# A change to a kernel

A Trainium2 kernel in Tile for eight cores. Each change is traced through the code before it is run; then its result is given, and at the end why.

## The inputs

From the reference program:

~~~python
D_MODEL = 1024
BATCH = 1
SEQ = 1024
DEPTH = 2
CTX_LEN = 256
GRID_W = 64
D_MIX = D_MODEL
NORM_EPS = 1e-6
A_WIDTH = D_MIX // 4
A_GROUPS = 4
A_CHUNK = 128
A_LN_EPS = 1e-5
B_HEADS = 4
B_HEAD_DIM = D_MIX // 16
B_WIDTH = B_HEADS * 2 * B_HEAD_DIM
B_QBLOCK = 128
ROPE_THETA = 10000.0
C_HEADS = 4
C_HEAD_DIM = D_MIX // 16
C_WIDTH = C_HEADS * C_HEAD_DIM
C_CONV = 5
C_CHUNK = 64
IN_SPLITS = [A_WIDTH] * 3 + [B_WIDTH] * 4 + [C_WIDTH] * 4 + [C_HEADS] * 4
D_IN = sum(IN_SPLITS)
IN_OFFSETS = [int(o) for o in np.cumsum(IN_SPLITS)[:-1]]
kernel_name = 'hybrid_gmlp_diffattn_gdn_prefix_block'
_drawn_inputs = setup_float32
def setup_float32(seed: int = 0) -> dict:
    key = jax.random.key(0)
    ks = jax.random.split(key, 20)
    f32 = jnp.float32
    nrm = lambda k, s: jax.random.normal(k, s, dtype=f32)
    dt = jnp.exp(jax.random.uniform(ks[17], (DEPTH, 2, C_HEADS), dtype=f32,
                                    minval=math.log(1e-3), maxval=math.log(1e-1)))
    return {
        'x': nrm(ks[0], (BATCH, SEQ, D_MODEL)),
        'c': nrm(ks[1], (BATCH, D_MODEL)),
        'ctx': nrm(ks[2], (BATCH, CTX_LEN, D_MODEL)),
        'c_ctx': nrm(ks[3], (D_MODEL,)),
        'w_ada': nrm(ks[4], (DEPTH, D_MODEL, 3 * D_MODEL)) * (0.5 * D_MODEL ** -0.5),
        'b_ada': nrm(ks[5], (DEPTH, 3 * D_MODEL)) * 0.02,
        'norm_w': 1.0 + 0.02 * nrm(ks[6], (DEPTH, D_MODEL)),
        'w_in': nrm(ks[7], (DEPTH, D_MODEL, D_IN)) * D_MODEL ** -0.5,
        'w_out': nrm(ks[8], (DEPTH, D_MIX, D_MODEL)) * D_MIX ** -0.5,
        'a_ln_w': 1.0 + 0.02 * nrm(ks[9], (DEPTH, A_WIDTH)),
        'a_ws': nrm(ks[10], (DEPTH, A_GROUPS, A_CHUNK, A_CHUNK)) * A_CHUNK ** -0.5,
        'a_bs': 1.0 + 0.02 * nrm(ks[11], (DEPTH, A_GROUPS, A_CHUNK)),
        'b_lam': nrm(ks[12], (DEPTH, 4, B_HEAD_DIM)) * 0.1,
        'b_subln_w': 1.0 + 0.02 * nrm(ks[13], (DEPTH, 2 * B_HEAD_DIM)),
        'c_conv_w': nrm(ks[14], (DEPTH, C_CONV, 3 * C_WIDTH)) * C_CONV ** -0.5,
        'c_a_log': jnp.log(jax.random.uniform(ks[15], (DEPTH, 2, C_HEADS), dtype=f32, minval=1.0, maxval=16.0)),
        'c_dt_bias': dt + jnp.log(-jnp.expm1(-dt)),
        'c_norm_w': 1.0 + 0.02 * nrm(ks[16], (DEPTH, C_HEAD_DIM)),
        'final_norm_w': 1.0 + 0.02 * nrm(ks[18], (D_MODEL,)),
    }
def setup_float32(seed=0):
    import zlib
    import numpy as np
    out = dict(_drawn_inputs(seed))
    spreads = {}
    factors = {'ctx': 2.696,
     'norm_w': 6.181,
     'a_ln_w': 8.0,
     'a_bs': 8.0,
     'b_lam': 8.0,
     'b_subln_w': 64.0,
     'c_a_log': 3.483,
     'c_norm_w': 64.0,
     'final_norm_w': 8.364,
     'c_dt_bias': 2.696}
    for name, (base, spread) in spreads.items():
        noise = np.random.default_rng([zlib.crc32(name.encode()), seed]).standard_normal(out[name].shape)
        drawn = base * np.exp(spread * noise) if base else spread * noise
        out[name] = __import__('jax').numpy.asarray(drawn.astype(out[name].dtype))
    for name, factor in factors.items():
        out[name] = (out[name] * factor).astype(out[name].dtype)
    return out
def setup_inputs():
    return {k: jnp.asarray(v).astype(jnp.bfloat16) for k, v in setup_float32(0).items()}
~~~

## The kernel

This version passes the check below. Parts that the changes do not touch are left out, as marked.

~~~python
import math
import numpy as np
import concourse.bass as bass
from concourse import mybir
from concourse.replica_groups import CoreAddress, get_dma_mask_from_physical, logical_to_physical_core_id
dt = mybir.dt
A = mybir.AluOpType
F = mybir.ActivationFunctionType
X = mybir.AxisListType.X
F32, F16, BF = dt.float32, dt.float16, dt.bfloat16
AXES = ("core_a", "core_b", "hbm")
G8 = [list(range(8))]
YS = 64.0
NT = 10
GRP = [(0, 4), (4, 8), (8, 10)]
FB, FC, FY = 482, 320, 192
W32, W16 = 398, 1042
def input_shard_spec():
    return {
        "x": (None, AXES, None),
        "w_ada": (None, None, AXES),
        "b_ada": (None, AXES),
    }
# ... lines 24 to 41 left out
    same = (n_[:, None] // 16) == (n_[None, :] // 16)
# ... lines 43 to 65 left out
def kernel(tc, ins, outs):
# ... lines 67 to 70 left out
    V, S, P, PE, SY = nc.vector, nc.scalar, nc.gpsimd, nc.tensor, nc.sync
    def mm(o, l, r, start=True, stop=True, **k):
        return PE.matmul(o, lhsT=l, rhs=r, start=start, stop=stop, **k)
    def tt(e, o, a, b, op):
        return e.tensor_tensor(out=o, in0=a, in1=b, op=op)
    def ts(e, o, a, s1, s2, op0, op1):
        return e.tensor_scalar(out=o, in0=a, scalar1=s1, scalar2=s2, op0=op0, op1=op1)
    def stt(e, o, a, s, b, op0, op1):
        return e.scalar_tensor_tensor(out=o, in0=a, scalar=s, in1=b, op0=op0, op1=op1)
    def after(inst, prev):
        info = mybir.DependencyInfo(mybir.DependencyClass.NoSync, mybir.DependencyReason.DATA)
        tc.add_manual_dep(inst.ins, prev.ins.name, info, reason="engine order")
        return inst
    def follow(inst, prev):
        info = mybir.DependencyInfo(mybir.DependencyClass.Sync, mybir.DependencyReason.DATA)
        tc.add_manual_dep(inst.ins, prev.ins.name, info, reason="engine order")
    def bc(ap, ax, shape):
        return ap.unsqueeze(ax).to_broadcast(shape)
    with tc.sbuf_pool(name="cst", bufs=1) as cst, tc.sbuf_pool(name="wk", bufs=1) as wk, \
            tc.sbuf_pool(name="wk2", bufs=2) as wk2, \
            tc.psum_pool(name="pc", bufs=3) as pcp, tc.psum_pool(name="pd", bufs=1) as pdp, tc.psum_pool(name="pb", bufs=2) as pbp:
        with tc.block(schedule_with_timeline_sim=True):
            def cp(shape=(128, 512), dtype=F32):
                return pcp.tile(list(shape), dtype, name="cps", tag="c")
            def dp(shape=(128, 512), dtype=F32):
                return pdp.tile(list(shape), dtype, name="dps", tag="d")
            def bp():
                return pbp.tile([128, 1024], F32, name="bps", tag="b")
            rows = cst.tile([16, 128], BF, name="rows")
            rowd = cst.tile([22, 128], BF, name="rowd")
            rowb = cst.tile([8, 128], BF, name="rowb")
            xs = [wk.tile([128, 1024], BF, name="x0", tag="fo"), wk.tile([32, 1024], BF, name="x1", tag="kn"), wk.tile([128, 1024], BF, name="x2", tag="gtrC")]
            ids = cst.tile([128, 128], F16, name="ids")
            wada = wk.tile([128, 8, 384], BF, name="wada", tag="sq")
            stg = wk.tile([128, 8, 784], BF, name="stg", tag="stg")
            wi0 = ins["w_in"][0].rearrange("(k p) c -> p k c", p=128)
            t16 = cst.tile([128, W16], F16, name="t16")
            t32 = cst.tile([128, W32], F32, name="t32")
            aldt = cst.tile([128, 4], BF, name="aldt")
            ET = mybir.EngineType
# ... lines 111 to 129 left out
            idb = cst.tile([128, 128], BF, name="idb")
            V.tensor_copy(idb[:], id16)
            def gate_on(t_, src):
                V.tensor_copy(t_, src)
            def load_stg(l, gate=None):
                wi = ins["w_in"][l].rearrange("(k p) c -> p k c", p=128)
                t_ = wk.tile([128, 8, 784], BF, name="stg", tag="stg")
                if gate is not None and l == 1:
                    gate_on(t_[0:1, 0, 0:1], gate)
                    gate_on(t_[0:1, 0, 768:769], gate)
                SY.dma_start(out=t_[:, 0:4, 0:768], in_=wi[:, 0:4, 2816:3584])
                SY.dma_start(out=t_[:, :, 768:784], in_=wi[:, :, 3840:3856])
                return t_
            def load_stg2(l, t_, gate):
                wi = ins["w_in"][l].rearrange("(k p) c -> p k c", p=128)
                gate_on(t_[0:1, 4, 0:1], gate)
                SY.dma_start(out=t_[:, 4:8, 0:768], in_=wi[:, 4:8, 2816:3584])
            def load_wb(l, gate=None):
                wi = ins["w_in"][l].rearrange("(k p) c -> p k c", p=128)
                t_ = wk.tile([128, 8, 1536], BF, name="WB", tag="WB")
                for a, b in ((0, 512), (512, 1024), (1024, 1536)):
                    if gate is not None:
                        gate_on(t_[0:1, 0, a:a + 1], gate)
                    SY.dma_start(out=t_[:, :, a:b], in_=wi[:, :, 768 + a:768 + b])
                return t_
            def load_wz(l, gates):
                wi = ins["w_in"][l].rearrange("(k p) c -> p k c", p=128)
                t_ = wk.tile([128, 8, 1536], BF, name="WZ", tag="WZ")
                load_wz2(l, t_, gates)
                return t_
            def load_wz2(l, t_, gates):
                wi = ins["w_in"][l].rearrange("(k p) c -> p k c", p=128)
                for (a, b, o_), gate in zip(((0, 768, 0), (2304, 2816, 768), (3584, 3840, 1280)), gates):
                    if gate is not None:
                        gate_on(t_[0:1, 0, o_:o_ + 1], gate)
                        SY.dma_start(out=t_[:, :, o_:o_ + b - a], in_=wi[:, :, a:b])
            def load_wo(l, gate=None):
                t_ = wk.tile([128, 8, 1024], BF, name="Wo", tag="Wo")
                if gate is not None:
                    gate_on(t_[0:1, 0, 0:1], gate)
                SY.dma_start(out=t_[:], in_=ins["w_out"][l].rearrange("(k p) c -> p k c", p=128))
                return t_
            cs = t32[:, 0:256].rearrange("p (a b) -> p a b", b=128)
            id32, pcs = t32[:, 256:384], t32[:, 384:398]
            mhalf = cst.tile([128, 20], F32, name="mhalf")
            V.memset(mhalf[:], -0.5)
            onesb = cst.tile([128, 1], BF, name="onesb")
            V.memset(onesb[:], 1.0)
            eps = cst.tile([128, 2], F32, name="eps")
            V.memset(eps[:], 1e-6)
            ones16 = cst.tile([128, 128], F16, name="ones16")
            V.memset(ones16[:], 1.0)
            def rsqrt_(o, i, n, w):
                tt(P, o, i, mhalf[0:n, 0:w], A.pow)
            I32 = dt.int32
            ada = [cst.tile([128, 24, 2], F32, name="ada%d" % l) for l in range(2)]
            snds = []
            def ada_layer(l, wt, mid=None):
# ... lines 188 to 191 left out
                snd = cst.tile([128, 3, 2], F32, name="adas%d" % l)
                snds.append(snd)
                tt(V, snd[:], ps[:, 0:6].rearrange("p (a b) -> p a b", b=2), bc(vec[:, 32 + 3 * l:35 + 3 * l], 2, [128, 3, 2]), A.add)
                with tc.collective(replica_groups=G8, shared_outs=[ada[l][:]], sems=1) as cc:
                    (s,) = cc.sems
                    n = cc.remote_dma_broadcast_einops(ada[l][:].rearrange("p (r j) v -> p r (j v)", j=3), snd[:].rearrange("p j v -> p (j v)"), remote_sem=s, repeat="R p f -> S p R f")
                    cc.wait_inc(s, n, acquire=[ada[l][:]])
                if mid is not None:
                    mid()
                sc = cst.tile([128, 2, 8], F32, name="sc%d" % l)
                ga = cst.tile([128, 2, 8], F32, name="ga%d" % l)
# ... lines 203 to 205 left out
            def gates(l):
                for v in range(2):
                    ts(V, adas[l][2][:, v], ada[l][:, 16:24, v], YS, None, A.mult, A.bypass)
            vec = cst.tile([128, 48], F32, name="vec")
            cact = cst.tile([128, 2, 8], F16, name="cact")
            adas = [None, None]
            hT = wk.tile([128, 8, 288], F16, name="hT", tag="hT")
            with tc.manual_schedule(engines={ET.DVE, ET.PE, ET.Activation, ET.SP}):
                ssx = cst.tile([128, 4], F32, name="ssx")
                rsx = cst.tile([128, 4], F32, name="rsx")
                junk = wk.tile([128, 1024], BF, name="junk", tag="x2")
                th0 = cst.tile([128, 16], F32, name="th0")
                sil = cst.tile([128, 16], F32, name="sil")
# ... lines 219 to 225 left out
                def xsq(i, n):
                    S.activation(junk[0:n], xs[i][:], F.Square, accum_out=ssx[0:n, i:i + 1])
                    ts(V, ssx[0:n, i:i + 1], ssx[0:n, i:i + 1], 1.0 / 1024, 1e-6, A.mult, A.add)
                    rsqrt_(rsx[0:n, i:i + 1], ssx[0:n, i:i + 1], n, 1)
                def xnt(i, n):
                    xn = wk.tile([n, 1024], F16, name="xn%d" % i, tag=("Dob", "R", "kz")[i])
                    ts(V, xn[:], xs[i][:], rsx[0:n, i:i + 1], None, A.mult, A.bypass)
                    ps = cp((128, 1024), F16)
                    for k in range(8):
                        PE.transpose(ps[:, k * n:(k + 1) * n], xn[:, k * 128:(k + 1) * 128], id16[0:n, 0:n])
                    xns[i] = xn
                    tps[i] = ps[:, 0:8 * n].rearrange("p (k n) -> p k n", n=n)
# ... lines 238 to 242 left out
                def mid():
                    for a, b in ((1, 2), (2, 4)):
                        gate_on(stg[0:1, a, 0:1], snds[0][0:1, 0, 0:1])
                        SY.dma_start(out=stg[:, a:b, 0:768], in_=wi0[:, a:b, 2816:3584])
                    SY.dma_start(out=t32[:], in_=tab32[bass.ds(pid, 1)][0])
                    SY.dma_start(out=stg[:, 4:6, 0:768], in_=wi0[:, 4:6, 2816:3584])
                    SY.dma_start(out=stg[:, 6:8, 0:768], in_=wi0[:, 6:8, 2816:3584])
                    xsq(1, 32)
                    xnt(1, 32)
# ... lines 252 to 260 left out
                crow = cst.tile([20, 128], BF, name="crow")
# ... lines 262 to 271 left out
                nA = cst.tile([128, 2], F32, name="nA")
                dtb = cst.tile([128, 2], F32, name="dtb")
# ... lines 274 to 277 left out
                WB = wk.tile([128, 8, 1536], BF, name="WB", tag="WB")
                wb0 = SY.dma_start(out=WB[:, :, 0:256], in_=wi0[:, :, 768:1024])
            dqks = []
            xT = wk.tile([128, 8, 160], BF, name="xT", tag="xT0")
            wsT = cst.tile([128, 2, 4, 128], BF, name="wsT")
            wsTc = cst.tile([128, 4, 32], BF, name="wsTc")
            nlam = cst.tile([128, 2], F32, name="nlam")
            wz = cst.tile([128, 2, 6], F32, name="wz")
            law = cst.tile([128, 4], F32, name="law")
            bsf = cst.tile([128, 2, 2, 128], BF, name="bsf")
            bscf = cst.tile([128, 2, 32], F32, name="bscf")
            lin = [0.8 - 0.6 * math.exp(-0.3 * l) for l in range(2)]
            def consts_b():
                lmf = wk.tile([128, 2, 2, 64], F32, name="lmf", tag="qd")
                tt(V, lmf[:], lamr[:, :, 0:4:2, :], lamr[:, :, 1:4:2, :], A.mult)
                lms = cst.tile([128, 4], F32, name="lms")
                V.tensor_reduce(out=lms[:], in_=lmf[:].rearrange("p a b c -> p (a b) c"), axis=X, op=A.add)
                lme = cst.tile([128, 4], F32, name="lme")
                S.activation(lme[:], lms[:], F.Exp)
                ts(V, law[:], vec[:, 38:42], 0.5 / YS, None, A.mult, A.bypass)
                for l in range(2):
                    tt(V, nlam[:, l:l + 1], lme[:, 2 * l + 1:2 * l + 2], lme[:, 2 * l:2 * l + 1], A.subtract)
                    ts(V, nlam[:, l:l + 1], nlam[:, l:l + 1], -lin[l], None, A.add, A.bypass)
                    ts(V, nlam[:, l:l + 1], nlam[:, l:l + 1], pcs[:, 13:14], pcs[:, 12:13], A.mult, A.add)
                    ts(V, wz[:, l, 0:4], vec[:, 42 + l:43 + l].to_broadcast([128, 4]), 0.5 * (1.0 - lin[l]) / YS, None, A.mult, A.bypass)
                    ts(V, wz[:, l, 4:6], vec[:, 44 + l:45 + l].to_broadcast([128, 2]), 0.5 / YS, None, A.mult, A.bypass)
                ts(V, bsf[:], bsb[:], 0.5 / YS, None, A.mult, A.bypass)
                ts(V, bscf[:], bsc[:], 0.5 / YS, None, A.mult, A.bypass)
                pt = cp((128, 1024), BF)
                for l in range(2):
                    for g in range(4):
                        PE.transpose(pt[:, (l * 4 + g) * 128:(l * 4 + g + 1) * 128], wsr[:, l, g, :], idb[:])
                S.copy(wsT[:].rearrange("p l g i -> p (l g i)"), pt[:])
                pt = cp((128, 1024), BF)
                for g in range(4):
                    PE.transpose(pt[:, g * 32:(g + 1) * 32], wsrc[:, g, :], idb[0:32, 0:32])
                S.copy(wsTc[:].rearrange("p g i -> p (g i)"), pt[:, 0:128])
                for i, n, o0 in ((0, 128, 0), (1, 32, 128)):
                    ps = cp((128, 1024), BF)
                    for k in range(8):
                        PE.transpose(ps[:, k * n:(k + 1) * n], xs[i][:, k * 128:(k + 1) * 128], idb[0:n, 0:n])
                    S.copy(xT[:, :, o0:o0 + n], ps[:, 0:8 * n].rearrange("p (k n) -> p k n", n=n))
            def consts():
                pt = cp((128, 1024), BF)
                PE.transpose(pt[:, 0:20], crow[:], idb[0:20, 0:20])
                PE.transpose(pt[:, 32:40], rowb[:], idb[0:8, 0:8])
                V.tensor_copy(vec[:, 38:46], pt[:, 32:40])
                cw = cst.tile([128, 20], F32, name="cw")
                V.tensor_copy(cw[:], pt[:, 0:20])
                for l in range(2):
                    dqk = wk.tile([128, 5, 128], F16, name="dqk", tag="dqk%d" % l)
                    dv_ = wk.tile([64, 5, 64], F16, name="dv_", tag="dv%d" % l)
                    for j in range(5):
                        ts(V, dqk[:, j], id16, cw[:, l * 5 + j:l * 5 + j + 1], None, A.mult, A.bypass)
                        ts(V, dv_[:, j], ids[0:64, 0:64], cw[0:64, 10 + l * 5 + j:11 + l * 5 + j], None, A.mult, A.bypass)
                    dqks.append((dqk, dv_))
                gates(0)
            pe_d = PE.snap(PE.partition_id() % 2)
            dv_d = V.snap(V.partition_id() % 2)
            def scan_c(d, p):
                return d * (1 - 2 * p) + p if p < 2 else d * (11 - 2 * p) + p
            pe_c = [PE.snap(scan_c(pe_d, p) * 64) for p in range(NT)]
            dv_c = [V.snap(scan_c(dv_d, p) * 64) for p in range(NT)]
            pe_s = [PE.snap(scan_c(pe_d, p) * 64 - 128) if p > 1 else pe_c[p] for p in range(NT)]
            dv_s = [V.snap(scan_c(dv_d, p) * 64 - 128) if p > 1 else dv_c[p] for p in range(NT)]
            SEP = lambda l: l == 0
            for l in range(2):
                TOKS = [(0, 128)] + ([(128, 32)] if l == 0 else [])
                sC = wk.tile([128, 8, FC], F16, name="sC", tag="sq")
                V.memset(sC[64:128, 0:8:2, 160:320], 0.0)
                psg = cp()
                for k in range(8):
                    mm(psg[64:80, 0:160], stg[:, k, 768:784], hT[:, k, 0:160], k == 0, k == 7)
                gx = wk.tile([128, 4, 160], F32, name="gx", tag="thz")
                gxa, gez, gsp = [gx[g80, i_] for i_ in range(3)]
                gq = wk.tile([128, 160], F16, name="gq", tag="rr")
# ... lines 354 to 361 left out
                for k in range(8):
                    for t in range(2):
                        for z in range(3):
                            m_ = mm(cps_[t][:, z * 160:(z + 1) * 160], stg[:, k, z * 256 + t * 128:z * 256 + (t + 1) * 128], hT[:, k, 0:160], k == 0 and z == 0, k == 7 and z == 2)
                            if k or z:
                                after(m_, prev[t])
# ... lines 368 to 375 left out
                if l == 0:
# ... lines 377 to 379 left out
                    wsr = wk.tile([128, 2, 4, 128], BF, name="wsr", tag="GT")
                    wb0 = after(SY.dma_start(out=wsr[:], in_=ins["a_ws"][:, :, :, :].rearrange("l g i j -> i l g j")), wb0)
                    wsrc = wk.tile([32, 4, 128], BF, name="wsrc", tag="AT")
                    wb0 = after(SY.dma_start(out=wsrc[:], in_=ins["a_ws"][0, :, bass.ds((pid % 4) * 32, 32), :].rearrange("g i j -> i g j")), wb0)
                    bsb = wk.tile([128, 2, 2, 128], BF, name="bsb", tag="UW")
                    bsc = wk.tile([128, 2, 32], BF, name="bsc", tag="Sa")
# ... lines 386 to 390 left out
                    lamr = wk.tile([128, 2, 4, 64], BF, name="lamr", tag="kd")
                    wb0 = after(SY.dma_start(out=lamr[:], in_=ins["b_lam"][:, :, :].partition_broadcast(128)), wb0)
                rC = wk.tile([128, 8, FC], F16, name="rC", tag="gtrC")
                with tc.collective(replica_groups=G8, shared_outs=[rC[:]], sems=1) as cc:
                    (s,) = cc.sems
                    n = cc.remote_dma_broadcast_einops(rC[:], sC[:], remote_sem=s, rearrange="R p S f -> S p R f")
                    cc.wait_inc(s, n, acquire=[rC[:]])
                if l == 0:
                    xsq(2, 128)
                    xnt(2, 128)
                    for k in range(8):
                        S.activation(hT[:, k, 160:288], tps[2][:, k], F.Identity, scale=sc[:, 1, k:k + 1], bias=sh[1][:, k:k + 1])
                    consts()
                dqk, dv_ = dqks[l]
                sB = wk.tile([128, 8, FB], F16, name="sB", tag="sB")
                V.memset(sB[:, :, 448:450], 1.0)
                if l == 1:
                    V.memset(sB[:, :, 128:160], 0.0)
                for q in range(2):
                    c0 = 512 * q
                    o0 = 160 * q
                    pw = bp() if SEP(l) else None
                    ps, psc = (pw[:, 0:512], pw[:, 512:1024]) if SEP(l) else (cp(), cp())
                    for t in range(4):
                        for k in range(8):
                            mm(ps[:, t * 128:(t + 1) * 128], WB[:, k, c0 + t * 128:c0 + (t + 1) * 128], hT[:, k, 0:128], k == 0, k == 7)
                        if l == 0 or q == 1:
                            for k in range(8):
                                mm(psc[:, t * 32:(t + 1) * 32], WB[:, k, c0 + t * 128:c0 + (t + 1) * 128], hT[:, k, 128:160], k == 0, k == 7)
                    q16 = wk.tile([128, 512], F16, name="q16", tag="q16")
                    S.copy(q16[:], ps[:])
                    if l == 0 or q == 1:
                        S.copy(sB[:, 0:8:2, o0 + 128:o0 + 160], psc[:, 0:128].rearrange("p (t n) -> p t n", n=32))
                    pr = dp() if SEP(l) else cp()
                    mm(pr[:], rot16, q16[:])
                    t1 = wk.tile([128, 4, 128], F32, name="t1", tag="Igl")
                    t2 = wk.tile([128, 4, 128], F32, name="t2", tag="Bm")
                    tt(V, t1[:], ps[:].rearrange("p (t n) -> p t n", n=128), bc(cs[:, 0], 1, [128, 4, 128]), A.mult)
                    tt(V, t2[:], pr[:].rearrange("p (t n) -> p t n", n=128), bc(cs[:, 1], 1, [128, 4, 128]), A.mult)
                    tt(V, sB[:, 0:8:2, o0:o0 + 128], t1[:], t2[:], A.add)
                pw = bp() if SEP(l) else None
                ps = pw[:, 0:512] if SEP(l) else cp()
                for k in range(8):
                    mm(ps[:], hT[:, k, 0:128], WB[:, k, 1024:1536], k == 0, k == 7)
                S.copy(sB[:, 0:8:2, 320:448], ps[:].rearrange("p (t n) -> p t n", n=128))
                ps = pw[:, 512:1024] if SEP(l) else cp()
                for t in range(4):
                    for k in range(8):
                        mm(ps[:, t * 32:(t + 1) * 32], WB[:, k, 1024 + t * 128:1024 + (t + 1) * 128], hT[:, k, 128:160], k == 0, k == 7)
                S.copy(sB[:, 0:8:2, 450:482], ps[:, 0:128].rearrange("p (t n) -> p t n", n=32))
                V.tensor_copy(sB[:, 1:8:2, :], sB[:, 0:8:2, :])
                if l == 0:
                    WZ = load_wz(0, [sB[0:1, 7, 0:1]] * 2 + [None])
                rB = wk.tile([128, 8, FB], F16, name="rB", tag="rB")
                with tc.collective(replica_groups=G8, shared_outs=[rB[:]], sems=1) as cc:
                    (s,) = cc.sems
                    n = cc.remote_dma_broadcast_einops(rB[:], sB[:], remote_sem=s, rearrange="R p S f -> S p R f")
                    cc.wait_inc(s, n, acquire=[rB[:]])
                if l == 0:
                    load_wz2(0, WZ, [None] * 2 + [rB[0:1, 0, 0:1]])
                    Wo = load_wo(0, rB[0:1, 0, 0:1])
                    consts_b()
                qkc = wk.tile([128, 260], F16, name="qkc", tag="qkc")
                qkl = wk.tile([128, 1028], F16, name="qkl", tag="qkl")
                vvc = wk.tile([80, 260], F16, name="vvc", tag="vvc")
                vvl = wk.tile([80, 1028], F16, name="vvl", tag="vvl")
# ... lines 457 to 468 left out
                gb = wk.tile([128, NT, 2], F32, name="gb", tag="beta")
                V.tensor_copy(gb[:], gv)
                lbx = t16[64:80, 912:913].to_broadcast([16, 128])
                gh = wk.tile([128, NT], F16, name="gh", tag="gh")
                V.tensor_copy(gh[:], gv[:, :, 1])
                x2 = wk.tile([128, NT, 192], F16, name="x2", tag="x2")
                xq, xk, xv = x2[:, :, 0:64], x2[:, :, 64:128], x2[:, :, 128:192]
                sqk = wk.tile([128, NT, 128], F32, name="sqk", tag="sq")
                ss = wk.tile([128, 2, NT], F32, name="ss", tag="ss")
                rs = wk.tile([128, 2, NT], F32, name="rs", tag="rs")
                fac = wk.tile([128, 4, NT], F32, name="fac", tag="fac")
                fq, fkbg, fkd, fvb = [fac[:, i] for i in range(4)]
                kn = wk.tile([128, NT, 64], F16, name="kn", tag="kn")
# ... lines 482 to 484 left out
                def conv(c):
                    ps = cp()
                    for u in range(2):
                        cc_ = c + u
                        bq, bv, o_ = (qkc, vvc, cc_ * 128) if cc_ < 2 else (qkl, vvl, (cc_ - 2) * 128)
                        for j in range(5):
                            mm(ps[:, u * 192:u * 192 + 128], bq[:, o_ + j:o_ + j + 128], dqk[:, j], j == 0, j == 4)
                        for j in range(5):
                            mm(ps[:, u * 192 + 128:u * 192 + 192], bv[0:64, o_ + j:o_ + j + 128], dv_[:, j], j == 0, j == 4)
                    th = wk.tile([128, 384], F32, name="th", tag="th")
                    S.activation(th[:], ps[:, 0:384], F.Tanh, scale=0.5)
                    stt(V, x2[:, c:c + 2, :].rearrange("p c f -> p (c f)"), th[:], 1.0, ps[:, 0:384], A.add, A.mult)
                def norm(e, i, a, b, aft=None):
                    x_ = x2[:, a:b, (64 if i == 0 else 0):(128 if i == 0 else 64)]
                    sq_ = tt(e, sqk[:, a:b, i * 64:i * 64 + 64], x_, x_, A.mult)
                    if aft is not None:
                        after(sq_, aft)
                    V.tensor_reduce(out=ss[:, i, a:b], in_=sqk[:, a:b, i * 64:i * 64 + 64], axis=X, op=A.add)
                    ts(V, ss[:, i, a:b], ss[:, i, a:b], 4e-6, None, A.add, A.bypass)
                    tt(P, rs[:, i, a:b], ss[:, i, a:b], mhalf[:, 0:b - a], A.pow)
                conv(0)
                gt = wk.tile([128, NT, 128], F16, name="gt", tag="gtrC")
# ... lines 507 to 511 left out
                ee = wk.tile([128, 48], F32, name="ee", tag="ee")
# ... lines 513 to 515 left out
                DT = wk.tile([128, NT, 128], F16, name="DT", tag="Z5")
                D = wk.tile([128, NT, 128], F16, name="D", tag="Dob")
                def decay(d_, a, b):
                    ps = cp()
                    if d_ is D:
                        mm(ps[:, 0:(b - a) * 128], mgt, fl(gt, a, b))
                    for c in range(a, b) if d_ is DT else ():
                        po_ = ps[:, (c - a) * 128:(c - a + 1) * 128]
                        b_, o_ = (vvc, c * 128) if c < 2 else (vvl, (c - 2) * 128)
                        mm(po_, gt[:, c], mgt, True, False)
                        mm(po_, b_[64:80, 2 + o_:2 + o_ + 128], lbx, False, True)
                    S.activation(fl(d_, a, b), ps[:, 0:(b - a) * 128], F.Exp)
                KL = wk.tile([128, NT * 512], F16, name="KL", tag="stg")
# ... lines 529 to 531 left out
                M16 = wk.tile([128, NT, 128], F16, name="M16", tag="Z0")
                Lo = wk.tile([128, NT, 128], F16, name="Lo", tag="Z1")
                R = wk.tile([128, NT, 128], F16, name="R", tag="R")
                F1 = wk.tile([128, NT, 128], F16, name="F1", tag="Z3")
                def flip(dst, src_, a, b):
                    ps = cp((128, 1024), F16)
                    for c in range(a, b):
                        PE.transpose(ps[0:64, (c - a) * 128:(c - a + 1) * 128], src_[:, c], id16)
                    S.copy(fl(dst, a, b), ps[0:64, 0:(b - a) * 128])
                def keys(a, b):
                    tt(V, kn[:, a:b], xk[:, a:b], bc(rs[:, 0, a:b], 2, [128, b - a, 64]), A.mult)
                    flip(kT, kn, a, b)
                def gram(a, b):
                    ps = cp()
                    for c in range(a, b):
                        mm(ps[:, (c - a) * 128:(c - a + 1) * 128], kT[:, c], kT[:, c])
                    tt(V, Lm[:, a:b], f3(ps, b - a), DT[:, a:b], A.mult)
                    tt(V, M16[:, a:b], Lm[:, a:b], bc(m16[:, 1], 1, [128, b - a, 128]), A.mult)
                    return tt(P, Lo[:, a:b], Lm[:, a:b], bc(m16[:, 2], 1, [128, b - a, 128]), A.mult)
                def tflip(a, b):
                    ps = cp((128, 1024), F16)
                    for c in range(a, b):
                        PE.transpose(ps[:, (c - a) * 128:(c - a + 1) * 128], M16[:, c], id16)
                    S.copy(fl(F1, a, b), ps[:, 0:(b - a) * 128])
                g0, g1, g2 = GRP
                conv(2)
# ... lines 558 to 560 left out
                keys(*g0)
# ... lines 562 to 565 left out
                gram(*g0)
# ... lines 567 to 575 left out
                for a, b in GRP:
                    decay(D, a, b)
                    dlast = tt(P, D[:, a:b], D[:, a:b], bc(m16[:, 0], 1, [128, b - a, 128]), A.mult)
                ts(V, fvb, beta, 0.5, None, A.mult, A.bypass)
                tt(V, fkbg, rs[:, 0], beta, A.mult)
                stt(V, fkbg, fkbg, -1.0, eg, A.mult, A.mult)
                tt(V, fkd, rs[:, 0], ed, A.mult)
                kd = wk.tile([128, NT, 64], F16, name="kd", tag="kd")
                qd = wk.tile([128, NT, 64], F16, name="qd", tag="qd")
                for o_, x_, f_ in ((R[:, :, 0:64], xv, fvb), (R[:, :, 64:128], xk, fkbg), (kd, xk, fkd), (qd, xq, eg)):
                    for a, b in GRP:
                        tt(P, o_[:, a:b], x_[:, a:b], bc(f_[:, a:b], 2, [128, b - a, 64]), A.mult)
                Igl = wk.tile([64, NT, 64], F32, name="Igl", tag="Igl")
                for a, b in GRP:
                    tt(P, Igl[:, a:b], bc(id32[0:64, 0:64], 1, [64, b - a, 64]), bc(ee[0:64, 20 + a:20 + b], 2, [64, b - a, 64]), A.mult)
                def attn(a, b):
                    ps = cp()
                    for c in range(a, b):
                        mm(ps[:, (c - a) * 128:(c - a + 1) * 128], kT[:, c], qT[:, c])
                    tt(V, At[:, a:b], f3(ps, b - a), D[:, a:b], A.mult)
# ... lines 596 to 599 left out
                def comp(ps, i_, lh, rh):
                    for c in range(NT):
                        mm(ps[:, i_ * 160 + c * 16:i_ * 160 + c * 16 + 16], lh[:, c], rh if rh is ic16 else rh[:, c])
                def cview(ps, i_):
                    return ps[:, i_ * 160:i_ * 160 + 160].rearrange("p (c x) -> p c x", x=16)
                def expand(nm, tag, src_):
                    t_ = wk.tile([128, NT, 128], F16, name=nm, tag=tag)
                    for a, b in GRP:
                        n = b - a
                        tt(V, t_[:, a:b].rearrange("p c (b x) -> p c b x", x=16), src_[:, a:b].unsqueeze(2).to_broadcast([128, n, 8, 16]), bde.unsqueeze(1).to_broadcast([128, n, 8, 16]), A.mult)
                    return t_
                def ctile(nm, z=1, tag=None):
                    return wk.tile([128, z, NT, 16], F16, name=nm, tag=tag or nm)
# ... lines 613 to 662 left out
                def zt(i, nm):
                    return wk.tile([128, NT, 128], F16, name=nm, tag="Z%d" % i)
# ... lines 665 to 667 left out
                Y0 = wk.tile([128, NT, 128], F16, name="Y0", tag="Z5")
# ... lines 669 to 678 left out
                UW = wk.tile([128, NT, 128], F16, name="UW", tag="UW")
# ... lines 680 to 682 left out
                AT = wk.tile([64, NT * 64], F16, name="AT", tag="AT")
                Bm = wk.tile([64, NT * 64], F32, name="Bm", tag="Bm")
                GT = wk.tile([64, NT, 128], F16, name="GT", tag="GT")
# ... lines 686 to 703 left out
                sYall = wk.tile([128, 8, FY], F16, name="sYall", tag="sB")
                sYct = wk.tile([32, 8, FY], F16, name="sYct", tag="sYct")[:]
                sY, sYc = sYall[:, 0:8], sYct
                Sc = wk.tile([64, 128], F16, name="Sc", tag="Sc")
                Sl = wk.tile([64, 512], F16, name="Sl", tag="Sa")
# ... lines 709 to 731 left out
                yT = wk.tile([128, 8, 160], F16, name="yT", tag="yT")
                uz = wk.tile([128, 2, 160], F32, name="uz", tag="uz")
                zsT = wk.tile([128, 6, 160], F16, name="zsT", tag="zsT")
                NL = 160 if l == 0 else 128
                def az_uz(t):
                    ps = dp()
                    for i_, c0 in ((0, 512), (160, 0)):
                        for k in range(8):
                            mm(ps[:, i_:i_ + NL], WZ[:, k, c0 + t * 128:c0 + (t + 1) * 128], hT[:, k, 0:NL], k == 0, k == 7)
                    tha = wk2.tile([128, 160], F32, name="tha", tag="tha")
                    S.activation(tha[:, 0:NL], ps[:, 0:NL], F.Tanh, scale=0.5)
                    after(stt(V, tha[:, 0:NL], tha[:, 0:NL], 1.0, ps[:, 0:NL], A.add, A.mult), cin)
                    tt(V, uz[:, t, 0:NL], tha[:, 0:NL], ps[:, 160:160 + NL], A.mult)
                def az_v(q):
# ... lines 746 to 749 left out
                    st6 = wk2.tile([128, 6], F32, name="st6", tag="st6")
                    after(V.bn_stats(out=st6[:], in_=ps[:, 0:256]), cin)
                    mv = wk2.tile([128, 2], F32, name="mv", tag="mv")
                    V.bn_aggr(out=mv[:], in_=st6[:])
                    rv = wk2.tile([128, 2], F32, name="rv", tag="rv")
                    ts(V, rv[:, 0:1], mv[:, 1:2], 1e-5, None, A.add, A.bypass)
                    rsqrt_(rv[:, 1:2], rv[:, 0:1], 128, 1)
                    vln = wk2.tile([128, 256], F16, name="vln", tag="vln")
                    ts(V, vln[:], ps[:, 0:256], mv[:, 0:1], rv[:, 1:2], A.subtract, A.mult)
                    return vln
                def az_mix(q, vln):
# ... lines 761 to 767 left out
                    for t in range(2):
                        s1 = wk2.tile([128, 128], F32, name="s1", tag="s1")
# ... lines 770 to 773 left out
                def az_z(g_):
                    ps = dp()
                    for i_ in range(3):
                        c0 = 768 + (3 * g_ + i_) * 128
                        for k in range(8):
                            mm(ps[:, i_ * NL:(i_ + 1) * NL], WZ[:, k, c0:c0 + 128], hT[:, k, 0:NL], k == 0, k == 7)
                    thz = wk.tile([128, 480], F32, name="thz", tag="thz")
                    S.activation(thz[:, 0:3 * NL], ps[:, 0:3 * NL], F.Tanh, scale=0.5)
                    after(stt(V, thz[:, 0:3 * NL], thz[:, 0:3 * NL], 1.0, ps[:, 0:3 * NL], A.add, A.mult), cin)
                    tt(P, zsT[:, 3 * g_:3 * g_ + 3, 0:NL], thz[:, 0:3 * NL].rearrange("p (t n) -> p t n", n=NL), bc(wz[:, l, 3 * g_:3 * g_ + 3], 2, [128, 3, NL]), A.mult)
# ... lines 784 to 796 left out
                kz = wk.tile([128, 1280], F16, name="kz", tag="kz")
                ts(V, kz[:, 0:1024].rearrange("p (r n) -> p r n", n=128), rB[:, :, 160:288], pcs[:, 0:1], pcs[:, 9:10], A.mult, A.add)
                ts(V, kz[:, 1024:1280].rearrange("p (r n) -> p r n", n=32), rB[:, :, 288:320], pcs[:, 0:1], pcs[:, 9:10], A.mult, A.add)
                qz = wk.tile([128, 1280], F16, name="qz", tag="qz")
# ... lines 801 to 803 left out
                vtc = wk.tile([128, 256], F16, name="vtc", tag="vtc")
                V.tensor_copy(vtc[:].rearrange("p (r n) -> p r n", n=32), rB[:, :, 450:482])
                vx = wk.tile([128, 2, 129], F16, name="vx", tag="vx")
# ... lines 807 to 812 left out
                mx = wk.tile([128, 10], F32, name="mx", tag="mx")
                PTa = wk.tile([128, 2, NT, 512], F16, name="PTa", tag="WB")
# ... lines 815 to 834 left out
                def nmax(half):
                    nt = 4 if half < 2 else 2
                    dg = wk2.tile([128, 4, 128], BF, name="dg", tag="dg")
                    for t in range(nt):
                        ts(V, dg[:, t], idb[:], mx[:, half * 4 + t:half * 4 + t + 1], None, A.mult, A.bypass)
                    ps = bp()
                    mm(ps[:, 0:nt * 128], noh, dg[:, 0:nt].rearrange("p t n -> p (t n)"))
                    qs = qz[:, half * 512:half * 512 + nt * 128]
                    tt(V, qs, ps[:, 0:nt * 128], qs, A.add)
                def st_exp(half):
                    qs = qz[:, half * 512:half * 512 + 512]
                    for kt in range(0, NT, 2):
                        ps = bp()
                        for u in range(2):
                            mm(ps[:, u * 512:(u + 1) * 512], kz[:, (kt + u) * 128:(kt + u + 1) * 128], qs)
                        S.activation(PTa[:, half, kt:kt + 2].rearrange("p a q -> p (a q)"), ps[:], F.Exp, scale=0.125)
                def av(half):
                    for grp in ((0, 1, 2), (3,)):
                        ps = dp()
                        for i, t in enumerate(grp):
                            for kt in range(NT):
                                mm(ps[:, i * 129:(i + 1) * 129], PTa[:, half, kt, t * 128:(t + 1) * 128], vt(kt), kt == 0, kt == NT - 1)
                        n = len(grp)
                        pv = ps[:, 0:n * 129].rearrange("p (t e) -> p t e", e=129)
                        rc = wk2.tile([128, 3], F32, name="rc", tag="rc")
                        V.reciprocal(rc[:, 0:n], pv[:, :, 128])
                        stt(V, sY[:, half * 4 + grp[0]:half * 4 + grp[0] + n, 0:128], pv[:, :, 0:128], nlam[:, l:l + 1], bc(rc[:, 0:n], 2, [128, n, 128]), A.mult, A.mult)
                    return rc
                if l == 0:
# ... lines 864 to 869 left out
                    PTc = wk.tile([128, 2, 256], F16, name="PTc", tag="PTc")
                    S.activation(PTc[:].rearrange("p a q -> p (a q)"), ps[:, 0:512], F.Exp, scale=0.125)
                    for grp in ((0, 1, 2), (3, 4, 5), (6, 7)):
# ... lines 873 to 878 left out
                        rc = wk2.tile([128, 3], F32, name="rc", tag="rc")
# ... lines 880 to 887 left out
                if l == 0:
                    wada = wk.tile([128, 8, 384], BF, name="wada", tag="sq")
# ... lines 890 to 892 left out
                else:
                    xtok = wk.tile([128, 1024], F32, name="xtok", tag="x2")
                    fin = wk.tile([128, 8, 1024], BF, name="fin", tag="WZ")
# ... lines 896 to 906 left out
                    fw = wk.tile([128, 1024], BF, name="fw", tag="qkl")
# ... lines 908 to 915 left out
                rY = wk.tile([128, 8, FY], F16, name="rY", tag="gtrC")
                sends = [(rY, sY)]
                if l == 0:
                    rYc = wk.tile([32, 8, FY], F16, name="rYc", tag="x2")
                    sends.append((rYc, sYc))
                for r_, s_ in reversed(sends):
                    with tc.collective(replica_groups=G8, shared_outs=[r_[:]], sems=1) as cc:
                        (s,) = cc.sems
                        n = cc.remote_dma_broadcast_einops(r_[:], s_[:], remote_sem=s, rearrange="R p S f -> S p R f")
                        cc.wait_inc(s, n, acquire=[r_[:]])
                def finish(ti):
                    o0, n = TOKS[ti]
                    r_ = sends[ti][0]
                    o6 = wk.tile([n, 768], F16, name="o6", tag="Z3" if ti == 0 else "Z5")
# ... lines 930 to 933 left out
                    sqb = wk.tile([n, 12, 64], F32, name="sqb", tag="sq" if ti == 0 else "kn")
                    st = wk.tile([n, 32], F32, name="st", tag="st%d" % o0)
# ... lines 936 to 942 left out
                    rh = wk.tile([n, 8], F16, name="rh", tag="rh%d" % o0)
                    with nc.allow_low_precision(reason="scale of an fp16 row"):
                        V.reciprocal(rh[:], st[:, 8:16])
                    yt = wk.tile([n, 768], F16, name="yt", tag="R" if ti == 0 else "Z0")
# ... lines 947 to 952 left out
                if l == 0:
                    x1 = wk.tile([128, 8, 160], F32, name="x1", tag="xT1")
                    xs1 = wk.tile([128, 8, 160], F16, name="xs1", tag="Z1")
                    sqx = wk.tile([128, 8, 160], BF, name="sqx", tag="UW")
                    st = wk.tile([128, 4], F32, name="stx", tag="stx")
                    V.memset(st[:], 1.0)
                    rr = wk.tile([128, 160], F16, name="rr", tag="rr")
                    hT = wk.tile([128, 8, 288], F16, name="hT", tag="hT")
                    sc, sh, _ = adas[1]
                    rsh = cst.tile([128, 2], F16, name="rsh")
                    gbc = wk.tile([128, 1024], F16, name="gbc", tag="fo")
# ... lines 964 to 1004 left out
                    WZ = load_wz(1, [None, rYc[0:1, 0, 0:1], None])
# ... lines 1006 to 1009 left out
                    WB = load_wb(1, rY[0:1, 0, 0:1])
# ... lines 1011 to 1018 left out
                else:
                    finish(0)
                    sf = wk.tile([128, 4], F32, name="sf", tag="sf")
                    xw = wk.tile([128, 1024], F32, name="xw", tag="sq")
                    junkf = wk.tile([128, 1024], F32, name="junkf", tag="gtrC")
                    fo = wk.tile([128, 1024], BF, name="fo", tag="kn")
# ... lines 1025 to 1036 left out
        with tc.collective(replica_groups=G8, shared_outs=[fin[:]], sems=2) as cc:
            for arm in tc.SwitchCoreId([mybir.EngineType.Pool], n=256):
# ... lines 1039 to 1044 left out
                if me == 0:
                    for q in range(2):
                        cc.wait_inc(cc.sems[q], sum(bin(m_).count("1") for m_ in masks), acquire=[fin[:, :, q * 512:(q + 1) * 512]])
        for q in range(2):
            SY.dma_start(out=ov[:, :, q * 512:(q + 1) * 512], in_=fin[:, :, q * 512:(q + 1) * 512])
~~~

## The check

Each version is built for the chip and then run in the instruction-level simulator with its race detector on. The run must end, and the outputs must be finite and agree with the reference within bounds. A version can fail by a data race, a semaphore race, a deadlock, NaN or inf, wrong values, a read of memory that it has not written, or a refusal by the build. The simulator fills memory that was never written with NaN and refuses most reads of bytes that still belong to an earlier tile. Tile gives a tile its slot at its first write; tiles of one tag take their slots in the order in which the code first writes them, while other ready work may be reordered; a deadlock over slots is found when the kernel is built. The race detector takes semaphore waits and drains, with what follows from them, as order. Queue order serves between TensorE's matmuls and transposes, except in the row-tile case below; on another engine it does not order a compute instruction's write after an earlier compute instruction's read, whatever the distance. It also counts as data races, when nothing orders them, two engines on one PSUM bank and 32-partition quadrant, reads included; two matmuls from different row tiles of one tiling mode into one bank and quadrant; and two Pool instructions in which different Q7 cores both read or both write the same 16 partitions, the cores being counted from each operand's start partition. A wait on an engine's compute instruction covers its earlier compute instructions. Most reads of SBUF or PSUM bytes last written under another tensor's name are refused, padding included.

## Change 1, to the kernel above

~~~diff
--- before.py
+++ after.py
@@ -341,6 +341,7 @@
             pe_s = [PE.snap(scan_c(pe_d, p) * 64 - 128) if p > 1 else pe_c[p] for p in range(NT)]
             dv_s = [V.snap(scan_c(dv_d, p) * 64 - 128) if p > 1 else dv_c[p] for p in range(NT)]
             SEP = lambda l: l == 0
+            WZ = Wo = None
             for l in range(2):
                 TOKS = [(0, 128)] + ([(128, 32)] if l == 0 else [])
                 sC = wk.tile([128, 8, FC], F16, name="sC", tag="sq")
@@ -402,54 +403,59 @@
                         S.activation(hT[:, k, 160:288], tps[2][:, k], F.Identity, scale=sc[:, 1, k:k + 1], bias=sh[1][:, k:k + 1])
                     consts()
                 dqk, dv_ = dqks[l]
-                sB = wk.tile([128, 8, FB], F16, name="sB", tag="sB")
-                V.memset(sB[:, :, 448:450], 1.0)
-                if l == 1:
-                    V.memset(sB[:, :, 128:160], 0.0)
-                for q in range(2):
-                    c0 = 512 * q
-                    o0 = 160 * q
+                rB = None
+                def bblk():
+                    nonlocal rB, WZ, Wo
+                    sB = wk.tile([128, 8, FB], F16, name="sB", tag="sB")
+                    V.memset(sB[:, :, 448:450], 1.0)
+                    if l == 1:
+                        V.memset(sB[:, :, 128:160], 0.0)
+                    for q in range(2):
+                        c0 = 512 * q
+                        o0 = 160 * q
+                        pw = bp() if SEP(l) else None
+                        ps, psc = (pw[:, 0:512], pw[:, 512:1024]) if SEP(l) else (cp(), cp())
+                        for t in range(4):
+                            for k in range(8):
+                                mm(ps[:, t * 128:(t + 1) * 128], WB[:, k, c0 + t * 128:c0 + (t + 1) * 128], hT[:, k, 0:128], k == 0, k == 7)
+                            if l == 0 or q == 1:
+                                for k in range(8):
+                                    mm(psc[:, t * 32:(t + 1) * 32], WB[:, k, c0 + t * 128:c0 + (t + 1) * 128], hT[:, k, 128:160], k == 0, k == 7)
+                        q16 = wk.tile([128, 512], F16, name="q16", tag="q16")
+                        S.copy(q16[:], ps[:])
+                        if l == 0 or q == 1:
+                            S.copy(sB[:, 0:8:2, o0 + 128:o0 + 160], psc[:, 0:128].rearrange("p (t n) -> p t n", n=32))
+                        pr = dp() if SEP(l) else cp()
+                        mm(pr[:], rot16, q16[:])
+                        t1 = wk.tile([128, 4, 128], F32, name="t1", tag="Z2" if l == 0 else "Igl")
+                        t2 = wk.tile([128, 4, 128], F32, name="t2", tag="Z4" if l == 0 else "Bm")
+                        tt(V, t1[:], ps[:].rearrange("p (t n) -> p t n", n=128), bc(cs[:, 0], 1, [128, 4, 128]), A.mult)
+                        tt(V, t2[:], pr[:].rearrange("p (t n) -> p t n", n=128), bc(cs[:, 1], 1, [128, 4, 128]), A.mult)
+                        tt(V, sB[:, 0:8:2, o0:o0 + 128], t1[:], t2[:], A.add)
                     pw = bp() if SEP(l) else None
-                    ps, psc = (pw[:, 0:512], pw[:, 512:1024]) if SEP(l) else (cp(), cp())
+                    ps = pw[:, 0:512] if SEP(l) else cp()
+                    for k in range(8):
+                        mm(ps[:], hT[:, k, 0:128], WB[:, k, 1024:1536], k == 0, k == 7)
+                    S.copy(sB[:, 0:8:2, 320:448], ps[:].rearrange("p (t n) -> p t n", n=128))
+                    ps = pw[:, 512:1024] if SEP(l) else cp()
                     for t in range(4):
                         for k in range(8):
-                            mm(ps[:, t * 128:(t + 1) * 128], WB[:, k, c0 + t * 128:c0 + (t + 1) * 128], hT[:, k, 0:128], k == 0, k == 7)
-                        if l == 0 or q == 1:
-                            for k in range(8):
-                                mm(psc[:, t * 32:(t + 1) * 32], WB[:, k, c0 + t * 128:c0 + (t + 1) * 128], hT[:, k, 128:160], k == 0, k == 7)
-                    q16 = wk.tile([128, 512], F16, name="q16", tag="q16")
-                    S.copy(q16[:], ps[:])
-                    if l == 0 or q == 1:
-                        S.copy(sB[:, 0:8:2, o0 + 128:o0 + 160], psc[:, 0:128].rearrange("p (t n) -> p t n", n=32))
-                    pr = dp() if SEP(l) else cp()
-                    mm(pr[:], rot16, q16[:])
-                    t1 = wk.tile([128, 4, 128], F32, name="t1", tag="Igl")
-                    t2 = wk.tile([128, 4, 128], F32, name="t2", tag="Bm")
-                    tt(V, t1[:], ps[:].rearrange("p (t n) -> p t n", n=128), bc(cs[:, 0], 1, [128, 4, 128]), A.mult)
-                    tt(V, t2[:], pr[:].rearrange("p (t n) -> p t n", n=128), bc(cs[:, 1], 1, [128, 4, 128]), A.mult)
-                    tt(V, sB[:, 0:8:2, o0:o0 + 128], t1[:], t2[:], A.add)
-                pw = bp() if SEP(l) else None
-                ps = pw[:, 0:512] if SEP(l) else cp()
-                for k in range(8):
-                    mm(ps[:], hT[:, k, 0:128], WB[:, k, 1024:1536], k == 0, k == 7)
-                S.copy(sB[:, 0:8:2, 320:448], ps[:].rearrange("p (t n) -> p t n", n=128))
-                ps = pw[:, 512:1024] if SEP(l) else cp()
-                for t in range(4):
-                    for k in range(8):
-                        mm(ps[:, t * 32:(t + 1) * 32], WB[:, k, 1024 + t * 128:1024 + (t + 1) * 128], hT[:, k, 128:160], k == 0, k == 7)
-                S.copy(sB[:, 0:8:2, 450:482], ps[:, 0:128].rearrange("p (t n) -> p t n", n=32))
-                V.tensor_copy(sB[:, 1:8:2, :], sB[:, 0:8:2, :])
-                if l == 0:
-                    WZ = load_wz(0, [sB[0:1, 7, 0:1]] * 2 + [None])
-                rB = wk.tile([128, 8, FB], F16, name="rB", tag="rB")
-                with tc.collective(replica_groups=G8, shared_outs=[rB[:]], sems=1) as cc:
-                    (s,) = cc.sems
-                    n = cc.remote_dma_broadcast_einops(rB[:], sB[:], remote_sem=s, rearrange="R p S f -> S p R f")
-                    cc.wait_inc(s, n, acquire=[rB[:]])
-                if l == 0:
-                    load_wz2(0, WZ, [None] * 2 + [rB[0:1, 0, 0:1]])
-                    Wo = load_wo(0, rB[0:1, 0, 0:1])
-                    consts_b()
+                            mm(ps[:, t * 32:(t + 1) * 32], WB[:, k, 1024 + t * 128:1024 + (t + 1) * 128], hT[:, k, 128:160], k == 0, k == 7)
+                    S.copy(sB[:, 0:8:2, 450:482], ps[:, 0:128].rearrange("p (t n) -> p t n", n=32))
+                    V.tensor_copy(sB[:, 1:8:2, :], sB[:, 0:8:2, :])
+                    if l == 0:
+                        WZ = load_wz(0, [sB[0:1, 7, 0:1]] * 2 + [None])
+                    rB = wk.tile([128, 8, FB], F16, name="rB", tag="rB")
+                    with tc.collective(replica_groups=G8, shared_outs=[rB[:]], sems=1) as cc:
+                        (s,) = cc.sems
+                        n = cc.remote_dma_broadcast_einops(rB[:], sB[:], remote_sem=s, rearrange="R p S f -> S p R f")
+                        cc.wait_inc(s, n, acquire=[rB[:]])
+                    if l == 0:
+                        load_wz2(0, WZ, [None] * 2 + [rB[0:1, 0, 0:1]])
+                        Wo = load_wo(0, rB[0:1, 0, 0:1])
+                        consts_b()
+                if l == 1:
+                    bblk()
                 qkc = wk.tile([128, 260], F16, name="qkc", tag="qkc")
                 qkl = wk.tile([128, 1028], F16, name="qkl", tag="qkl")
                 vvc = wk.tile([80, 260], F16, name="vvc", tag="vvc")
@@ -563,6 +569,8 @@
                 norm(V, 0, 4, 8)
                 decay(DT, *g1)
                 conv(8)
+                if l == 0:
+                    bblk()
                 gram(*g0)
                 norm(V, 0, 8, 10)
                 decay(DT, *g2)
~~~

### Trace

1. The hunks, in order.
 - Hunk 1 adds `WZ = Wo = None` before the layer loop. It touches Python names only.
 - Hunk 2 wraps the block that builds `sB`, sends `rB`, loads `WZ` and `Wo` and calls `consts_b()` into `bblk()`, with `nonlocal rB, WZ, Wo`. In layer 0 its `t1` and `t2` move from tags `Igl` and `Bm` to `Z2` and `Z4`. Layer 1 calls `bblk()` at the old place.
 - Hunk 3 calls `bblk()` in layer 0 after `conv(8)` and before `gram(*g0)`. This carries PSUM tags `b` (2 slots), `d` (1) and `c` (3), the SBUF tags of the block, one collective semaphore, and the reads made in `consts_b`.

2. Names. `nonlocal` needs bindings in `kernel`. `rB = None` and `WZ = Wo = None` provide them, and `bblk` is called in the iteration that defines it, so `l`, `sc` and `hT` have the right values. `WB`, `wsr`, `bsb`, `bsc` and `lamr` are only read inside nested functions. In layer 0 the printed uses of `rB` (`kz`, `vtc`) and of `WZ` (`az_uz`, `az_z`) come well after `gram`. The closure closes.

3. Shapes and space. `t1` and `t2` are [128, 4, 128] F32, which is 4*128*4 = 2048 B per partition. A `zt` tile is [128, 10, 128] F16, which is 2560 B. If both `Z2` and `Z4` are used by `zt`, nothing grows; the `zt` calls are in left-out lines, and the growth is at most 4096 B otherwise. The total cannot be formed from the printed lines. No new operand form appears: the same engines read and write the same memories as before.

4. Tags of tiles whose last reader has now moved later. `consts_b` reads old prologue tiles and loaded constants, so each tag is checked for a new owner whose first write now precedes `bblk()` in layer 0.
 - `wsr` on `GT`: the next owner is `GT`, allocated after the sweep, after `bblk`. Clear.
 - `wsrc` on `AT`: the next owner `AT` is likewise later. Clear.
 - `bsb` on `UW` and `bsc` on `Sa` (next owner `Sl`): later. Clear.
 - `lamr` on `kd`, `lmf` on `qd`: `kd` and `qd` are written after the `decay(D, a, b)` loop, hence after `bblk`. Clear.
 - `xs[0]` on `fo`: the next owner is `gbc`, near the end of layer 0. Clear.
 - `xs[1]` on `kn`: the tile list reads `wk.tile([32, 1024], BF, name="x1", tag="kn")`, and layer 0 has `kn = wk.tile([128, NT, 64], F16, name="kn", tag="kn")`. This one needs tracing.

5. Is `kn` first written before `consts_b` reads `x1`? In the code, `keys(*g0)` stands right after `conv(2)` and its left-out lines, and before `norm(V, 0, 4, 8)`, `decay(DT, *g1)`, `conv(8)`. It runs `tt(V, kn[:, a:b], xk[:, a:b], ...)` with a=0, b=4, the first printed write of `kn`. After it comes `bblk()`, whose last line in layer 0 is `consts_b()`. Its final loop has the trip `(1, 32, 128)`, which runs `PE.transpose(ps[:, k * n:(k + 1) * n], xs[i][:, k * 128:(k + 1) * 128], idb[0:n, 0:n])` with i=1, k=0..7. So eight reads of `x1` stand after the first write of `kn`. Before the change `consts_b()` stood ahead of `kn` altogether.

6. Is that only a delay? `wk` has `bufs=1`, so `kn` gets its slot only after `x1` is released, and the release depends on all accessors of `x1`, the eight transposes included. Other ready work may overtake, so the first write of `kn` could simply wait until `consts_b` is done. A similar pattern exists at `rC` on `gtrC`: `xsq(2, 128)` reads `x2` after the collective on `rC` in code order, and the collective can wait, because those reads need nothing that `rC` produces. The question is then whether the `x1` transposes need anything downstream of `kn`.

7. The PSUM side. The transposes of `x1` write `ps = cp((128, 1024), BF)`, tag `c`, three slots. `keys(*g0)` itself ends with `flip(kT, kn, a, b)`, which takes `ps = cp((128, 1024), F16)`, also tag `c`, and its first write is `PE.transpose(ps[0:64, ...], src_[:, c], id16)` with `src_` = `kn`. Tiles of one tag are first written in code order. The order on tag `c` is: `conv(2)`, the left-out ones, `flip` of `keys(*g0)`, the left-out ones behind it, `decay(DT, *g1)`, `conv(8)`, then the `consts_b` tiles: `pt` for `wsr`, `pt` for `wsrc`, `ps` for `xs[0]`, `ps` for `xs[1]`. The layer-0 projections in `bblk` use `bp()` and `dp()`, since `SEP(0)` is true, and do not alter this.

8. The chain closes into a ring:
 - the first write of `kn` waits for the release of `x1`;
 - that release waits for the eight transposes into the last `ps` of `consts_b`;
 - that `ps` gets its slot only after the earlier tag-`c` tile of `flip` has been first written;
 - that first write reads `kn[:, 0]`, which waits for the first write of `kn`.
 No schedule breaks it: reordering ready work cannot give `kn` its only slot, and the tag order is fixed.

9. Could an unseen line rescue it? Another source for `xT[:, :, 128:160]` or a different tag for one of the two tiles would, but both tags and the read are printed. The prologue's `xnt(1, 32)` reads `x1` too, but earlier, so it does not shorten the life of the tile.

10. Remaining places. `V.tensor_copy(sB[:, 1:8:2, :], ...)`, the collective on `rB` and its `wait_inc` move together, with their acquire. `load_wz` gates on `sB` and `load_wz2` on `rB` inside the same body, unchanged in order. `dp()` in `bblk` has its writes and readers inside the trip: `mm(pr[:], rot16, q16[:])` and then `t2`. No independent fault appears there.

11. Forecast. The certain fault is the slot ring between tag `kn` (`x1` against `kn`) and tag `c` (`flip` against the last `consts_b` tile). It is met when slots are assigned, at the build, before any race, stale read or wrong value could arise. The version is expected to fail as a deadlock.

Verdict before the run: it deadlocks (chance of passing: 4 in 100).

### Result

The version deadlocked.

~~~text
concourse.bass_interp.DeadlockException: Deadlock detected!
Tile qkl_2503 (needed by I-2508, InstMemset from kernel.py::464) is waiting for a slot of tag 'qkl' (without tag= or offset=, a tile's tag is its name) of pool 'wk' (bufs=1); all of that tag's slots are held by qkl_460.
Tile vvl_2505 (needed by I-2512, InstMemset from kernel.py::464) is waiting for a slot of tag 'vvl' (without tag= or offset=, a tile's tag is its name) of pool 'wk' (bufs=1); all of that tag's slots are held by vvl_462.
Tile Sc_3200 (needed by I-3202, InstMemset from kernel.py::717) is waiting for a slot of tag 'Sc' (without tag= or offset=, a tile's tag is its name) of pool 'wk' (bufs=1); all of that tag's slots are held by Sc_1423.
Tile vx_3385 (needed by I-3386, InstMemset from kernel.py::815) is waiting for a slot of tag 'vx' (without tag= or offset=, a tile's tag is its name) of pool 'wk' (bufs=1); all of that tag's slots are held by vx_1647.
Tile wada_1902 (needed by I-1903, InstDMACopy from kernel.py::898) is waiting for a slot of tag 'sq' of pool 'wk' (bufs=1); all of that tag's slots are held by sqk_491.
Tile kn_495 (needed by I-607, InstTensorTensor from kernel.py::75) is waiting for a slot of tag 'kn' (without tag= or offset=, a tile's tag is its name) of pool 'wk' (bufs=1); all of that tag's slots are held by x1_117.
Tile Wo_2232 (needed by I-2233, InstDMACopy from kernel.py::170) is waiting for a slot of tag 'Wo' (without tag= or offset=, a tile's tag is its name) of pool 'wk' (bufs=1); all of that tag's slots are held by Wo_884.
If the tiles on a line above must be live at the same time, raise bufs= for their tag or give some of them another tag.
Core 0, ins I-609, InstMatmult from kernel.py::545 deadlocked waiting for instruction I-607, InstTensorTensor from kernel.py::75 to complete in instruction I-609
Core 0, ins I-610, InstMatmult from kernel.py::545 deadlocked waiting for instruction I-607, InstTensorTensor from kernel.py::75 to complete in instruction I-610
[cut]
~~~

## Trying a fix

Steps 5 to 8 found it: `kn_495` (needed by I-607) waits for tag `kn`, held by `x1_117`, and I-609 and I-610, transposes from kernel.py::545, wait for I-607. The repair reads `x1` before `flip` enters tag `c`, without more SBUF or a later `kn`.

~~~diff
--- before.py
+++ after.py
@@ -313,4 +313,5 @@
                     PE.transpose(pt[:, g * 32:(g + 1) * 32], wsrc[:, g, :], idb[0:32, 0:32])
                 S.copy(wsTc[:].rearrange("p g i -> p (g i)"), pt[:, 0:128])
+            def x_turn():
                 for i, n, o0 in ((0, 128, 0), (1, 32, 128)):
                     ps = cp((128, 1024), BF)
@@ -457,4 +458,6 @@
                 if l == 1:
                     bblk()
+                else:
+                    x_turn()
                 qkc = wk.tile([128, 260], F16, name="qkc", tag="qkc")
                 qkl = wk.tile([128, 1028], F16, name="qkl", tag="qkl")
~~~

The transposes of `x1` now take tag `c` before `conv(0)`, so the slot of `kn` can be released without `flip`. They need only `xs`, `idb` and `xT`, all ready by then, and the space is unchanged. The projections and the `rB` send stay after `conv(8)`. The risk is a second ring that the first one hid, through the other tiles read in `consts_b` or an unseen owner of `Z2` or `Z4`; the printed tags show none. Chance of passing: 83 in 100.

The patched version passed the check.

The run confirms that reading `x1` ahead of `conv(0)` removes the ring, and no second ring showed; the patched version was not run on a chip. The patch cures the fault for the check. It gives up only the later place of the `xs` transposes: the projections, the `rB` send and the rest of `consts_b()` stay after `conv(8)`. Calling `bblk()` before `keys(*g0)` would be another place to mend.

## Why change 1 failed

The deciding rule is the check's own: tiles of one tag are first written in code order. It turns a wait for the one slot of `kn` into a ring, because `flip` stands ahead of the `consts_b` tiles on tag `c`. Before the change, `consts_b()` ran ahead of `keys(*g0)`, so the readers of `x1` had their tag `c` tiles first. The message does not print the tag `c` link; it is read from the code.

On a chip. The build stops while the instructions are being ordered, so no program exists and nothing reaches a chip.

The trace in hindsight. The forecast was right, and steps 5 to 8 decided it. Step 3 left the `zt` calls open, and so the growth from `Z2` and `Z4`; the patched version keeps those tags and passes, so space is settled. Step 10 named no second fault, and none showed: the patched version keeps the `rB` collective and the gated loads inside `bblk()`, called at the place that change 1 chose.

To carry over. When a block is moved later, list each single-slot tile it still reads and find the tag's next first write. If that write now stands earlier, check whether the moved read needs anything that comes after that write: a value computed from it, or a tile of a tag whose earlier tile is first written by one of that write's dependents.
